# A change to a kernel

A Trainium2 kernel in raw Bass. Each change is traced through the code before it is run; then its result is given, and at the end why.

## The inputs

From the reference program:

~~~python
D_MODEL = 1024
BATCH = 1
SEQ = 256
DEPTH = 2
N_EVEN = (DEPTH + 1) // 2
N_ODD = DEPTH // 2
D_A = D_MODEL // 2
D_B = D_MODEL // 2
CONV_A = 31
CONV_B = 3
D_IN_EVEN = 2 * D_A + 3 * D_B
D_RNN = D_MODEL
RNN_BLOCK = 256
RNN_HEADS = D_RNN // RNN_BLOCK
CONV_C = 4
LRU_C = 8.0
N_EXPERTS = 16
N_EXPERT_GROUPS = 4
EXPERTS_PER_GROUP = N_EXPERTS // N_EXPERT_GROUPS
TOP_K = 2
D_EXPERT = D_MODEL
MOE_BLOCK = 128
LN_EPS = 1e-5
ALPHA = (2.0 * DEPTH) ** 0.25
BETA = (8.0 * DEPTH) ** -0.25
HEAD_DIM = 64
A_HEADS = 4
IDX_HEADS = 8
IDX_DIM = 64
DSA_TOPK_MAX = 256
DSA_IDX_SCALE = (IDX_HEADS ** -0.5) * (IDX_DIM ** -0.5)
B_HEADS = 4
MOBA_BLOCK = 256
MOBA_TOPK = 3
MOBA_Q_CHUNK = 64
C_HEADS = 8
Q_BLOCK = 128
D_FF = 2816
ROPE_THETA = 10000.0
RMS_EPS = 1e-6
A_WIDTH = A_HEADS * HEAD_DIM
B_WIDTH = B_HEADS * HEAD_DIM
C_WIDTH = C_HEADS * HEAD_DIM
MIX_WIDTH = A_WIDTH + B_WIDTH + C_WIDTH
IN_WIDTH = sum(IN_SIZES)
_drawn_inputs = setup_inputs
def setup_inputs(seed=0):
    out = dict(first_inputs(seed))
    for name, value in second_inputs(seed + 1).items():
        if name != "x":
            out[name + "_2"] = value
    return out
def setup_inputs(seed=0):
    import zlib
    import numpy as np
    out = dict(_drawn_inputs(seed))
    spreads = {}
    factors = {'even_a_ln_g': 2.682,
     'even_a_ln_b': 2.754,
     'odd_b_gate_a': 7.209,
     'odd_b_gate_x': 6.414,
     'a_q_norm_2': 6.952,
     'a_k_norm_2': 7.623,
     'b_q_norm_2': 7.714,
     'b_k_norm_2': 7.604,
     'c_q_norm_2': 6.119,
     'c_k_norm_2': 6.311}
    for name, (base, spread) in spreads.items():
        noise = np.random.default_rng([zlib.crc32(name.encode()), seed]).standard_normal(out[name].shape)
        drawn = base * np.exp(spread * noise) if base else spread * noise
        out[name] = __import__('jax').numpy.asarray(drawn.astype(out[name].dtype))
    for name, factor in factors.items():
        out[name] = (out[name] * factor).astype(out[name].dtype)
    return out
~~~

## The kernel

This version passes the check below. Parts that the changes do not touch are left out, as marked.

~~~python
from contextlib import ExitStack
import concourse.bass as bass
from concourse import mybir
ALU = mybir.AluOpType
ACT = mybir.ActivationFunctionType
AX = mybir.AxisListType.X
F32 = mybir.dt.float32
F32R = mybir.dt.float32r
I32 = mybir.dt.int32
P = 128
SEQ = 256
TB = SEQ // P
D = 1024
KC = D // P
SLOT = 2048
RAW_SLOTS = 6
SPLIT_SLOTS = 3
AHEAD = 3
DEPTH = 2
ALPHA = (2.0 * DEPTH) ** 0.25
LN_EPS = 1e-5
RMS_EPS = 1e-6
# ... lines 23 to 33 left out
CAP = 64
# ... lines 35 to 37 left out
MOE_OWN = 6
# ... lines 39 to 44 left out
D_FF = 2816
FF_COLS = 256
FF_GROUPS = D_FF // FF_COLS
FF_CHUNKS = 3 * FF_GROUPS
X_LAYERS = 5
HD = 64
IN_WIDTH = 3792
IN_COLS = 474
IN_GROUPS = IN_WIDTH // IN_COLS
AQ, AK, AV, IQ, IK, IW, BQ, BK, BV, CQ, CK, CV, CF, CG = (
    0, 256, 320, 384, 896, 960, 968, 1224, 1480, 1736, 2248, 2760, 3272, 3280)
NORM_REGIONS = ((AQ, 5), (BQ, 8), (CQ, 16))
NORM_FIRST = (0, 5, 13)
# ... lines 58 to 71 left out
C_ODD_OUT = C_GATES + 2
C_LAYERS = C_ODD_OUT + KC
C_FFN1 = 0
C_MIX_IN = C_FFN1 + FF_CHUNKS
C_MIX_OUT = C_MIX_IN + 2 * IN_GROUPS
C_FFN2 = C_MIX_OUT + KC
LAYER_CHUNKS = C_FFN2 + FF_CHUNKS
# ... lines 79 to 88 left out
        VEC_AT[_name] = _at
        _at += _rows
# ... lines 91 to 97 stand in the diff
        return self + (-n)
    def times(self, m):
        return N(self.base * m, *[(r, k * m) for r, k in self.terms])
# ... lines 101 to 116 left out
def build_program(nc, A, out):
    ctx = ExitStack()
    with ctx:
        base = (nc.sbuf_base + 63) // 64 * 64
        place = [base]
        def at(name, shape, dt=F32):
            cols = 1
            for s in shape[1:]:
                cols *= s
            t = nc.alloc_sbuf_tensor_at(name, shape, dt, offset=place[0])
            place[0] += (cols * 4 + 31) // 32 * 32
            assert place[0] <= nc.sbuf_usable_end, name
            return t
        def sem(name):
            return ctx.enter_context(nc.semaphore(name))
        raw = [at(f"raw{i}", [P, SLOT]) for i in range(RAW_SLOTS)]
        split_base = place[0]
        w_hi = [at(f"w_hi{i}", [P, SLOT], F32R) for i in range(SPLIT_SLOTS)]
        w_lo = [at(f"w_lo{i}", [P, SLOT], F32R) for i in range(SPLIT_SLOTS)]
        x = at("x", [P, TB, D])
        xt_base = place[0]
        xT_hi = at("xT_hi", [P, KC, SEQ], F32R)
        xT_lo = at("xT_lo", [P, KC, SEQ], F32R)
        ident = at("ident", [P, P])
# ... lines 141 to 143 left out
        earlier = at("earlier", [P, 4, 4])
# ... lines 145 to 147 left out
        vecs = at("vecs", [P, VEC_COLS])
# ... lines 149 to 154 left out
        rmeps = at("rmeps", [P, 1])
        onec = at("onec", [P, 1])
# ... lines 157 to 162 stand in the diff
        spt = at("spt", [P, 4, 8])
        head_gain = at("head_gain", [P, 6, HD])
        fb = at("fb", [P, C_HEADS])
        count_i = at("count_i", [P, 1], I32)
# ... lines 167 to 217 left out
        own = [at(f"moe_own{i}", [P, SLOT]) for i in range(MOE_OWN)]
# ... lines 219 to 224 left out
        xn = at("xn", [P, TB, D])
        sg = at("sg", [P, 2, 512])
        hb = at("hb", [P, 512])
        hT_hi = at("hT_hi", [P, 2, 2, SEQ], F32R)
        hT_lo = at("hT_lo", [P, 2, 2, SEQ], F32R)
        place[0] = region
        proj = at("proj", [P, TB, IN_WIDTH])
# ... lines 232 to 253 left out
        QKT_BYTES = 20 * SEQ * 4
        sq = nc.alloc_sbuf_tensor_at("sq", [P, TB, 16 * HD], F32, offset=after_qkt - QKT_BYTES)
        rt_d = nc.alloc_sbuf_tensor_at("rt_d", [P, TB, 9 * HD], F32, offset=after_qkt - QKT_BYTES + 8192)
        rt_p = nc.alloc_sbuf_tensor_at("rt_p", [P, TB, 9 * HD], F32, offset=after_qkt - QKT_BYTES + 12800)
        acc = ctx.enter_context(nc.psum_tensor("acc", [P, 4, 512], F32))
        W = ctx.enter_context(nc.psum_tensor("W", [P, 4, 512], F32))
        landed = [sem(f"landed{i}") for i in range(RAW_SLOTS)]
        hi_ready = sem("hi_ready")
        lo_ready = sem("lo_ready")
        used = sem("used")
# ... lines 264 to 270 left out
        xt_ps, xt_hi_s, xt_lo_s = sem("xt_ps"), sem("xt_hi_s"), sem("xt_lo_s")
        tm_act, tm_dve = sem("tm_act"), sem("tm_dve")
# ... lines 273 to 275 left out
        x_ready = sem("x_ready")
        ev = {n: sem("ev_" + n) for n in ("pad", "sig", "a", "bx", "tp", "tr", "product", "summed", "conv", "back", "mv", "std", "an", "an_ps", "silu", "done")}
        od = {n: sem("od_" + n) for n in ("pad", "tp", "tr", "xc", "hi", "lo", "gates", "ri", "nla", "exp", "m2", "sqrt", "h", "out_hi", "done", "sp", "sp2")}
        rt = {n: sem("rt_" + n) for n in ("logitsT", "logits_sb", "logits", "max", "exp", "chosen", "ranks", "counts", "ready")}
# ... lines 280 to 286 stand in the diff
        ov = [{n: sem(f"ov{i}_" + n) for n in ("landed", "free", "tensor", "scalar", "vector")} for i in range(DEPTH)]
        stored = sem("stored")
        block = ctx.enter_context(nc.Block())
        def slot_of(c):
            return c.base % RAW_SLOTS
        def split_slot(c):
            return c.base % SPLIT_SLOTS
# ... lines 294 to 305 left out
        def ov_done(o, step, k):
# ... lines 307 to 315 stand in the diff
            w = heads * HD
            src = proj[:, :, src_at:src_at + w].rearrange("p b (h d) -> p b h d", d=HD)
# ... lines 318 to 328 left out
        def _(sp):
# ... lines 330 to 340 left out
            def projection(c0, w, groups, n, first=0, after_moe=None):
                for j in range(first, groups):
                    for half in range(2):
                        i = 2 * j + half
                        load(c0 + i, rows(w, 512 * half, 4, n * j, n), (4, n),
                             None if after_moe is None or i >= RAW_SLOTS else (after_moe, i))
            def out_projection(c0, w, order=range(KC)):
                for i, k in enumerate(order):
                    load(c0 + i, rows(w, k * P, 1, 0, D), (1, D))
# ... lines 350 to 370 left out
            def more_rounds(layer, crowd):
                o = ov[layer]
                with crowd:
                    with sp.Fori(0, ROUNDS - 1) as r:
                        with sp.Fori(0, NE) as e:
                            for i, name in enumerate(("moe_w1", "moe_w3", "moe_w2")):
                                w = A[name][layer, bass.ds(e, 1)].rearrange("a k n -> (a k) n")
                                for kc in range(KC):
                                    sp.wait_ge(o["free"], N(KC * i + kc + 1, (r, 24 * NE), (e, 24)).v)
                                    pair = w[256 * (kc // 2):256 * (kc // 2 + 1), :].rearrange("(p k) n -> p k n", k=2)
                                    sp.dma_start(ov_raw, pair[:, kc % 2, :]).then_inc(o["landed"], 16)
            def ffn(c0, l, which):
                wg = A[f"ffn{which}_w_gate_2"][bass.ds(l, 1)].rearrange("a k n -> (a k) n")
                wu = A[f"ffn{which}_w_up_2"][bass.ds(l, 1)].rearrange("a k n -> (a k) n")
                wd = A[f"ffn{which}_w_down_2"][bass.ds(l, 1)].rearrange("a k n -> (a k) n")
                def up(w, c, j):
# ... lines 387 to 393 stand in the diff
                    load(c, src, (2, D))
# ... lines 395 to 398 left out
                for j in range(2):
# ... lines 400 to 405 left out
                    up(wu, c + 1, j + 1)
# ... lines 407 to 414 stand in the diff
                    for t in range(2):
# ... lines 416 to 427 left out
            for i, name in enumerate(("odd_w_gate_a", "odd_w_gate_x")):
                src = A[name].rearrange("a h (c p) j -> p (a h c) j", p=P)
# ... lines 430 to 436 stand in the diff
                w_out = A["w_out_2"][bass.ds(l, 1)].rearrange("a k n -> (a k) n")
# ... lines 438 to 446 stand in the diff
            def load_ln(i):
                which, layer = 1 + i % 2, i // 2
                pool.dma_start(lng[:], A[f"ln{which}_g"][layer].partition_broadcast(P)).then_inc(ln_in, 16)
# ... lines 450 to 496 left out
            layer_norm(0)
# ... lines 498 to 504 stand in the diff
                    pool.dma_start(head_gain[:, i, :], src).then_inc(mx["in"], 16)
                src = A["forget_bias_2"][bass.ds(l, 1)].rearrange("a d -> (a d)").partition_broadcast(P)
                pool.dma_start(fb[:], src).then_inc(mx["in"], 16)
# ... lines 508 to 512 left out
        def _(act):
            s = nc.scalar
            def split(c, cols=SLOT, after_moe=None):
                if after_moe is not None:
                    act.wait_ge(moe_used, MOE_LAYER * (after_moe + 1))
                act.wait_ge(landed[slot_of(c)], landed_count(c).v)
# ... lines 519 to 533 stand in the diff
                    split(c0 + (2 * j + AHEAD), n_after(c0 + (2 * j + AHEAD)))
                    act.wait_ge(used, (c0 + (2 * j + 2)).v)
                    s.activation(dst[:, 0, n * j:n * (j + 1)], W[:, (2 * j) % 4, 0:n], ACT.Copy).then_inc(tm_act, 1)
                    split(c0 + (2 * j + 1 + AHEAD), n_after(c0 + (2 * j + 1 + AHEAD)))
# ... lines 538 to 544 left out
            def layer_norm(i, c_next=None):
# ... lines 546 to 548 left out
                s.activation(std[:], mv[:, :, 1], ACT.Sqrt, bias=lneps[:]).then_inc(ln_std, 1)
# ... lines 550 to 557 stand in the diff
            projection(N(C_EVEN_IN), u_even, EVEN_IN // 512, 512)
# ... lines 559 to 599 left out
            def out_projection(c0):
                for k in range(KC):
                    split(c0 + (k + AHEAD), n_after(c0 + (k + AHEAD)) if k + AHEAD < KC else SLOT)
# ... lines 603 to 641 left out
            def more_rounds(layer):
                o = ov[layer]
                with act.Fori(0, ROUNDS - 1) as r:
                    with act.Fori(0, NE) as e:
                        k = N(0, (r, NE), (e, 1))
                        act.wait_ge(*ov_done(o, "gathered", k))
                        s.activation(xe[0][:, :, 0:CAP], W[:, 3, :].rearrange("p (k t) -> p k t", t=CAP), ACT.Copy).then_inc(o["scalar"], 1)
                        act.wait_ge(*ov_done(o, "turned", k))
                        s.activation(pickT[:], W[:, 2, 0:SEQ], ACT.Copy)
                        s.activation(gslot[:], W[:, 2, SEQ:SEQ + 1], ACT.Copy)
                        act.drain().then_inc(o["scalar"], 1)
                        act.wait_ge(o["free"], (k.times(24) + (KC + 1)).v)
                        s.activation(gated[:], W[:, 0, :], ACT.Silu).then_inc(o["scalar"], 1)
                        act.wait_ge(o["free"], (k.times(24) + (3 * KC + 1)).v)
                        s.activation(Y[:], W[:, 2, :], ACT.Copy, scale=gslot[:]).then_inc(o["scalar"], 1)
# ... lines 657 to 698 left out
            tail(N(C_ODD_OUT), 2)
# ... lines 700 to 716 stand in the diff
                    s.activation(sg[:, parity, :], W[:, 2 * parity, :], ACT.Silu).then_inc(ff["sg"], 1)
                split(c0 + 3)
# ... lines 719 to 727 left out
                for t in range(2):
                    for k in range(3):
                        i = 2 + 3 * (FF_GROUPS - 3 + t) + k
                        if i + AHEAD < FF_CHUNKS or not last:
# ... lines 732 to 747 stand in the diff
                        heads = slice(NORM_FIRST[r], NORM_FIRST[r] + n)
                        if j == NORM_GROUP[r] + 1:
                            act.wait_ge(mx["ss"], (lay.times(3) + (r + 1)).v)
# ... lines 751 to 776 left out
                for u in range(8):
# ... lines 778 to 780 left out
                    for h in range(4):
                        s.activation(Sb[:, u % 2, h, 0:n], Sb[:, u % 2, h, 0:n], ACT.Exp, bias=amax[:, u, h:h + 1],
                                     accum_out=asum[:, u, h:h + 1])
                    act.drain().then_inc(mx["p"], 1)
                    act.wait_ge(mx["t"], (lay.times(8) + (u + 1)).v)
# ... lines 786 to 806 stand in the diff
            v = nc.vector
            def rest(c, cols=SLOT):
                dve.wait_ge(hi_ready, (c + 1).v)
                v.tensor_tensor(w_lo[split_slot(c)][:, 0:cols], raw[slot_of(c)][:, 0:cols],
                                w_hi[split_slot(c)][:, 0:cols].bitcast(F32), ALU.subtract).then_inc(lo_ready, 1)
            def n_after(c):
                for a in (C_EVEN_OUT, C_ODD_OUT):
# ... lines 814 to 831 stand in the diff
                    rest(c0 + (2 * j + AHEAD), n_after(c0 + (2 * j + AHEAD)))
                    dve.wait_ge(used, (c0 + (2 * j + 2)).v)
                    v.tensor_copy(dst[:, 1, n * j:n * (j + 1)], W[:, (2 * j + 1) % 4, 0:n]).then_inc(tm_dve, 1)
                    rest(c0 + (2 * j + 1 + AHEAD), n_after(c0 + (2 * j + 1 + AHEAD)))
# ... lines 836 to 838 left out
            def layer_norm(i, ready, count):
# ... lines 840 to 865 left out
                v.drain()
# ... lines 867 to 872 stand in the diff
            v.memset(rmeps[:], RMS_EPS)
            v.memset(onec[:], 1.0)
# ... lines 875 to 1112 left out
            remainder(1, "out_hi", "done")
            tail(N(C_ODD_OUT), 2)
# ... lines 1115 to 1137 stand in the diff
                    dve.wait_ge(ff["sg"], n.v)
                    v.tensor_tensor(hb[:], W[:, 2 * parity + 1, :], sg[:, parity, :], ALU.mult)
                    v.drain().then_inc(ff["h"], 1)
                    hi, lo = (t[:, parity].rearrange("p a t -> p (a t)") for t in (hT_hi, hT_lo))
# ... lines 1142 to 1155 left out
                for t in range(2):
                    for k in range(3):
                        i = 2 + 3 * (FF_GROUPS - 3 + t) + k
                        if i + AHEAD < FF_CHUNKS or not last:
# ... lines 1160 to 1166 stand in the diff
                def head_sums(r):
                    n = NORM_REGIONS[r][1]
# ... lines 1169 to 1190 left out
                for j in range(IN_GROUPS):
# ... lines 1192 to 1195 left out
                            v.tensor_scalar(head_gain[:, i, :], head_gain[:, i, :], QK_SCALE, None, ALU.mult)
                    for r in range(3):
# ... lines 1198 to 1204 stand in the diff
                        dve.wait_ge(tm_act, N(9 + j, (l, IN_GROUPS)).v)
# ... lines 1206 to 1273 left out
                for u in range(8):
# ... lines 1275 to 1289 left out
                    if u < 6:
                        best_keys(u // 3, *((0, 3), (3, 6), (6, 8))[u % 3])
                        if u % 3 == 2:
# ... lines 1293 to 1317 stand in the diff
            def transposes(call, src, waits, first=None):
                def turn(q, b):
                    for kk in range(2):
                        k = 2 * q + kk
                        last = t.transpose(W[:, q, kk * SEQ + b * P:kk * SEQ + (b + 1) * P], src[:, b, k * P:(k + 1) * P], ident[:])
                    return last
                if first is not None:
                    pe.wait_ge(*first)
                    for q in range(4):
                        turn(q, 0)
                for sm, n in waits:
                    pe.wait_ge(sm, n)
                for q in range(4):
                    if first is None:
                        turn(q, 0)
# ... lines 1333 to 1345 stand in the diff
                        if half == 0 and j >= 2:
                            pe.wait_ge(tm_act, (before + (j - 1)).v)
                            pe.wait_ge(tm_dve, (before + (j - 1)).v)
                        hi, lo = w_hi[split_slot(c)], w_lo[split_slot(c)]
                        for k in range(4):
# ... lines 1351 to 1353 left out
                            for b in range(TB):
                                tok = slice(b * P, (b + 1) * P)
# ... lines 1356 to 1382 stand in the diff
            pe.wait_ge(consts, 1)
# ... lines 1384 to 1566 left out
            for h in range(RNN_HEADS):
                if h % 2 == 0:
                    pe.wait_ge(od["lo"], h // 2 + 1)
                for jc in range(2):
# ... lines 1571 to 1573 left out
                    for part, c in enumerate((ga, gx)):
                        for ic in range(2):
                            cols = slice((2 * h + ic) * 256 + jc * P, (2 * h + ic) * 256 + (jc + 1) * P)
                            last = exact(W[:, i % 4, part * SEQ:(part + 1) * SEQ], w_hi[split_slot(c)][:, cols], w_lo[split_slot(c)][:, cols],
                                         xT_hi[:, 2 * h + ic, :], xT_lo[:, 2 * h + ic, :], ic == 0, ic == 1)
                    last.then_inc(od["gates"], 1)
# ... lines 1580 to 1605 stand in the diff
                    up(c, 2 * (1 - j_par))
                    up(c + 1, 2 * (1 - j_par) + 1)
                    down(c + 2, j_par, n, first, False)
                group(c0 + 2, 0, h0 + 1, True)
                group(c0 + 5, 1, h0 + 2, False)
# ... lines 1611 to 1620 stand in the diff
                        pe.wait_ge(mx["qkd"], (lay + 1).times(2).v)
# ... lines 1622 to 1663 left out
                for u in range(8):
# ... lines 1665 to 1685 left out
                                            start=(kb == 0), stop=(kb == b))
# ... lines 1687 to 1703 stand in the diff
    import numpy as np
# ... lines 1705 to 1709 left out
    for name, a in {**inputs, "rope_cos": cos, "rope_sin": sin}.items():
        a = np.ascontiguousarray(a)
        arrays[f"in_{name}"] = a
        A[name] = nc.dram_tensor(f"in_{name}", a.shape, mybir.dt.from_np(a.dtype), kind="ExternalInput").ap()
# ... lines 1714 to 1717 left out
~~~

## The check

Each version is built for the chip and then run in the instruction-level simulator with its race detector on. The run must end, and the outputs must be finite and agree with the reference within bounds. A version can fail by a data race, a semaphore race, a deadlock, NaN or inf, wrong values, a read of memory that it has not written, or a refusal by the build. The simulator fills memory that was never written with NaN and refuses most reads of bytes that still belong to an earlier tile. The race detector takes semaphore waits and drains, with what follows from them, as order. Queue order serves between TensorE's matmuls and transposes, except in the row-tile case below; on another engine it does not order a compute instruction's write after an earlier compute instruction's read, whatever the distance. It also counts as data races, when nothing orders them, two engines on one PSUM bank and 32-partition quadrant, reads included; two matmuls from different row tiles of one tiling mode into one bank and quadrant; and two Pool instructions in which different Q7 cores both read or both write the same 16 partitions, the cores being counted from each operand's start partition. A wait on an engine's compute instruction covers its earlier compute instructions. Most reads of SBUF or PSUM bytes last written under another tensor's name are refused, padding included.

## Change 1, to the kernel above

~~~diff
--- before.py
+++ after.py
@@ -91,7 +91,8 @@
 VEC_COLS = _at
 class N:
     def __init__(self, base, *terms):
-        self.base, self.terms = base, terms
+        self.base = base + sum(r * k for r, k in terms if isinstance(r, int))
+        self.terms = tuple((r, k) for r, k in terms if not isinstance(r, int))
     def __add__(self, n):
         return N(self.base + n, *self.terms)
     def __sub__(self, n):
@@ -157,6 +158,7 @@
         stats = at("stats", [P, TB, 2, 6])
         mv = at("mv", [P, TB, 2])
         std = at("std", [P, TB])
+        squares = at("squares", [P, 4])
         rstd = at("rstd", [P, TB])
         nmr = at("nmr", [P, TB])
         sp8 = at("sp8", [P, 8])
@@ -280,7 +282,7 @@
         me = {n: sem("me_" + n) for n in ("pick", "ga", "xe", "pt", "pte", "sg", "h", "tr", "hT", "y", "sc")}
         moe_landed = [sem(f"moe_landed{i}") for i in range(MOE_SLOTS)]
         moe_used = sem("moe_used")
-        rm = {n: sem("rm_" + n) for n in ("ssa", "ssd", "std", "rs", "xa", "xd")}
+        rm = {n: sem("rm_" + n) for n in ("ssd", "std", "rs", "xa", "xd", "acc0", "x0", "x1a")}
         ff = {n: sem("ff_" + n) for n in ("sg", "h", "hT")}
         mx = {n: sem("mx_" + n) for n in ("in", "sq", "ss", "std", "ng", "qkp", "qkd", "dup", "qkt", "qkta", "qktd", "is", "relu",
                                           "bias", "z", "e", "ln", "nlf", "s", "sb", "p", "t", "te", "o", "at", "x", "cg", "ib")}
@@ -307,9 +309,19 @@
             engine = next(n for n, steps in OV_STEPS.items() if step in steps)
             steps = OV_STEPS[engine]
             return o[engine], (k.times(len(steps)) + (steps.index(step) + 1)).v
-        def crowded(eng, layer, later=0):
+        def crowded(eng, layer):
             eng.wait_ge(rt["ready"], layer + 1)
-            return eng.If(eng.value_load(count_i[0:1, 0:1], min_val=0, max_val=SEQ) > later * SEQ + CAP)
+            return eng.If(eng.value_load(count_i[0:1, 0:1], min_val=0, max_val=SEQ) > CAP)
+        def turned_already(call):
+            if call.base < 4:
+                return 4 * call.base
+            l, i = divmod(call.base - 4, 4)
+            return 16 + 28 * l + (0, 8, 16, 20)[i]
+        def root_count(call):
+            l, i = divmod(call.base, 3)
+            return 5 * l + (1, 3, 4)[i]
+        def turned_block(b, kc):
+            return (W, acc)[b][:, kc // 2, P * (kc % 2):P * (kc % 2 + 1)]
         def vec(name, i):
             return vecs[:, VEC_AT[name] + i:VEC_AT[name] + i + 1]
         def rotate(eng, src_at, dst_at, heads, scratch):
@@ -387,7 +399,7 @@
                     src = w[:, bass.ds(j * FF_COLS, FF_COLS)].rearrange("(k p) n -> p k n", p=P)
                     load(c, src, (KC, FF_COLS))
                 def first_after_moe(i):
-                    if which == 1:
+                    if which == 1 and l == 0:
                         sp.wait_ge(moe_used, raw_freed(1, i))
                 def down(c, j):
                     src = wd[bass.ds(j * FF_COLS, FF_COLS), :].rearrange("(k p) n -> p k n", p=P)
@@ -407,8 +419,8 @@
                     if j == 0:
                         first_after_moe(4)
                     down(c + 2, j)
-                    if j == 0 and which == 1:
-                        more_rounds(1, crowded(sp, 1, l))
+                    if j == 0 and which == 1 and l == 0:
+                        more_rounds(1, crowded(sp, 1))
                     if j == 0:
                         first_after_moe(5)
                 with sp.Fori(1, (FF_GROUPS - 1) // 2) as i:
@@ -430,7 +442,7 @@
                 load(N(C_GATES + i), src, (8, 256))
             out_projection(N(C_ODD_OUT), A["odd_w_out"][0])
             moe(1, C_ODD_OUT + KC, (od["done"], 2))
-            with sp.Fori(0, DEPTH) as l:
+            for l in range(DEPTH):
                 c0 = N(C_LAYERS).plus(l, LAYER_CHUNKS)
                 ffn(c0 + C_FFN1, l, 1)
                 w_in = A["w_in_2"][bass.ds(l, 1)].rearrange("a k n -> (a k) n")
@@ -438,9 +450,12 @@
                 projection(c0 + C_MIX_IN, w_in, IN_GROUPS, IN_COLS)
                 out_projection(c0 + C_MIX_OUT, w_out)
                 ffn(c0 + C_FFN2, l, 2)
+            rows_out = out.rearrange("a (b p) d -> p (a b) d", p=P)
+            sp.wait_ge(rm["x0"], 1 + 3 * DEPTH)
+            sp.dma_start(rows_out[:, 0, :], x[:, 0, :]).then_inc(stored, 16)
             sp.wait_ge(x_ready, X_LAYERS + 3 * DEPTH)
-            sp.dma_start(out.rearrange("a (b p) d -> p (a b) d", p=P), x[:]).then_inc(stored, 16)
-            sp.wait_ge(stored, 16)
+            sp.dma_start(rows_out[:, 1, :], x[:, 1, :]).then_inc(stored, 16)
+            sp.wait_ge(stored, 32)
         @block.gpsimd
         def _(pool):
             g = nc.gpsimd
@@ -498,7 +513,7 @@
             layer_norm(1)
             layer_norm(2)
             layer_norm(3)
-            with pool.Fori(0, DEPTH) as l:
+            for l in range(DEPTH):
                 pool.wait_ge(x_ready, (N(X_LAYERS - 1, (l, 3))).v)
                 for i, name in enumerate(("a_q_norm_2", "a_k_norm_2", "b_q_norm_2", "b_k_norm_2", "c_q_norm_2", "c_k_norm_2")):
                     src = A[name][bass.ds(l, 1)].rearrange("a d -> (a d)").partition_broadcast(P)
@@ -519,15 +534,15 @@
                 if c.terms or c.base >= SPLIT_SLOTS:
                     act.wait_ge(used, (c - (SPLIT_SLOTS - 1)).v)
                 s.activation(w_hi[split_slot(c)][:, 0:cols], raw[slot_of(c)][:, 0:cols], ACT.Copy).then_inc(hi_ready, 1)
-            def transposed(call, gain=None):
+            def transposed(call):
                 for q in range(4):
-                    act.wait_ge(xt_ps, (call.times(4) + (q + 1)).v)
-                    if gain is None:
-                        last = s.activation(xT_hi[:, 2 * q:2 * q + 2, :].rearrange("p a t -> p (a t)"), W[:, q, :], ACT.Copy)
-                    else:
-                        for kk in range(2):
-                            last = s.activation(xT_hi[:, 2 * q + kk, :], W[:, q, kk * SEQ:(kk + 1) * SEQ], ACT.Copy,
-                                                scale=gain(2 * q + kk))
+                    act.wait_ge(xt_ps, turned_already(call) + q + 1)
+                    s.activation(xT_hi[:, 2 * q:2 * q + 2, :].rearrange("p a t -> p (a t)"), W[:, q, :], ACT.Copy).then_inc(xt_hi_s, 1)
+            def turned(call, gain, b, pairs=range(4)):
+                for q in pairs:
+                    act.wait_ge(xt_ps, turned_already(call) + 4 * b + q + 1)
+                    for kc in (2 * q, 2 * q + 1):
+                        last = s.activation(xT_hi[:, kc, b * P:(b + 1) * P], turned_block(b, kc), ACT.Copy, scale=gain(kc))
                     last.then_inc(xt_hi_s, 1)
             def projection(c0, dst, groups, n):
                 for j in range(groups):
@@ -550,8 +565,8 @@
                 act.wait_ge(ln_rs, i + 1)
                 s.activation(x[:, 1, :], x[:, 1, :], ACT.Identity, bias=nmr[:, 1:2], scale=rstd[:, 1:2]).then_inc(ln_x1a, 1)
                 if c_next is not None:
-                    split(N(c_next + 1), after_moe=i // 2)
-                    split(N(c_next + 2), after_moe=i // 2)
+                    for k in range(1, AHEAD - 1 if c_next == C_LAYERS else AHEAD):
+                        split(N(c_next + k), after_moe=i // 2)
             transposed(N(0))
             for c in range(AHEAD):
                 split(N(c))
@@ -700,17 +715,34 @@
             layer_norm(2)
             experts(1)
             layer_norm(3, C_LAYERS)
-            def rms(call):
+            def rms(call, at0, gain):
+                own = slice(0, 512)
+                s.activation(std[:, 0:1], onec[:], ACT.Sqrt)
+                act.wait_ge(rm["x0"], (call + 1).v)
+                s.activation(xn[:, 0, own], x[:, 0, own], ACT.Square, scale=D ** -0.5, accum_out=squares[:, 0:1])
+                act.drain()
+                act.wait_ge(rm["ssd"], at0.times(2).v + 1)
+                s.activation(std[:, 0:1], squares[:, 0:1], ACT.Sqrt, bias=squares[:, 1:2]).then_inc(rm["std"], 1)
+                act.wait_ge(rm["rs"], root_count(call))
+                s.activation(xn[:, 0, :], x[:, 0, :], ACT.Copy, scale=rstd[:, 0:1]).then_inc(rm["xa"], 1)
+                act.wait_ge(rm["x1a"], (call + 1).v)
+                s.activation(xn[:, 1, own], x[:, 1, own], ACT.Square, scale=D ** -0.5, accum_out=squares[:, 2:3])
+                act.drain()
+                xt = N(call.base + call.base // 3 + 4)
+                turned(xt, gain, 0, range(2))
+                act.wait_ge(rm["ssd"], at0.times(2).v + 2)
+                s.activation(std[:, 1:2], squares[:, 2:3], ACT.Sqrt, bias=squares[:, 3:4]).then_inc(rm["std"], 1)
+                turned(xt, gain, 0, range(2, 4))
+                turned(xt, gain, 1)
+            def mean_squares(call):
                 act.wait_ge(x_ready, (call + X_LAYERS).v)
-                s.activation(xn[:, 0, :], x[:, 0, :], ACT.Square, accum_out=std[:, 0:1])
-                act.drain().then_inc(rm["ssa"], 1)
-                act.wait_ge(rm["ssd"], (call + 1).v)
-                s.activation(std[:], std[:], ACT.Sqrt, bias=rmeps[:], scale=1.0 / D).then_inc(rm["std"], 1)
-                act.wait_ge(rm["rs"], (call + 1).v)
-                s.activation(xn[:, 0, :], x[:, 0, :], ACT.Copy, scale=rstd[:, 0:1]).then_inc(rm["xa"], 1)
+                for b in range(TB):
+                    s.activation(sq[:, b, :], x[:, b, :], ACT.Square, scale=D ** -0.5, accum_out=squares[:, b:b + 1])
+                act.drain()
+                s.activation(std[:], squares[:, 0:TB], ACT.Sqrt, bias=rmeps[:]).then_inc(rm["std"], 1)
             def gain_of(name, l):
                 a = VEC_AT[name]
-                return lambda k: vecs[:, bass.ds(l * KC + (a + k), 1)]
+                return lambda k: vecs[:, l * KC + a + k:l * KC + a + k + 1]
             def ffn(c0, last):
                 def silu(parity, consumed):
                     act.wait_ge(used, consumed.v)
@@ -732,16 +764,16 @@
                             split(c0 + (i + AHEAD))
                         if k == 0:
                             silu(1 - t, c0 + (i + 1))
-                if not last:
-                    split(c0 + (FF_CHUNKS - 1 + AHEAD))
             def mixer(l, c0):
                 lay = N(0, (l, 1))
                 c = c0 + C_MIX_IN
                 for j in range(IN_GROUPS):
                     split(c + (2 * j + 3), 4 * IN_COLS if 2 * j + 3 < 16 else D)
                     act.wait_ge(used, (c + (2 * j + 2)).v)
+                    if j == 0:
+                        act.wait_ge(rm["rs"], root_count(N(1, (l, 3))))
                     s.activation(proj[:, 0, IN_COLS * j:IN_COLS * (j + 1)], W[:, (2 * j) % 4, 0:IN_COLS],
-                                 ACT.Copy).then_inc(tm_act, 1)
+                                 ACT.Copy, scale=rstd[:, 0:1]).then_inc(tm_act, 1)
                     split(c + (2 * j + 4), 4 * IN_COLS if 2 * j + 4 < 16 else D)
                     for r in range(3):
                         at0, n = NORM_REGIONS[r]
@@ -786,21 +818,23 @@
                     s.activation(PT[:, :, 0:n], acc[:, 0:b + 1, :].rearrange("p a (h k) -> p (a h) k", k=n),
                                  ACT.Copy).then_inc(mx["te"], 1)
                 transposed(N(6, (l, 4)))
-                for k in range(KC):
+                for k in range(KC - 1):
                     split(c0 + (C_MIX_OUT + k + AHEAD), D if k + AHEAD < KC else SLOT)
-            with act.Fori(0, DEPTH) as l:
+            for l in range(DEPTH):
                 c0 = N(C_LAYERS).plus(l, LAYER_CHUNKS)
-                rms(N(0, (l, 3)))
-                transposed(N(4, (l, 4)), gain_of("ffn1_norm_2", l))
+                rms(N(0, (l, 3)), N(0, (l, 2)), gain_of("ffn1_norm_2", l))
+                split(c0 + (AHEAD - 1))
                 ffn(c0 + C_FFN1, False)
-                rms(N(1, (l, 3)))
-                transposed(N(5, (l, 4)), gain_of("mix_norm_2", l))
+                for b in range(TB):
+                    turned(N(5, (l, 4)), gain_of("mix_norm_2", l), b)
+                split(c0 + (C_FFN1 + FF_CHUNKS - 1 + AHEAD))
+                mean_squares(N(1, (l, 3)))
                 mixer(l, c0)
-                rms(N(2, (l, 3)))
-                transposed(N(7, (l, 4)), gain_of("ffn2_norm_2", l))
+                rms(N(2, (l, 3)), N(1, (l, 2)), gain_of("ffn2_norm_2", l))
+                split(c0 + (C_MIX_OUT + KC - 1 + AHEAD))
                 ffn(c0 + C_FFN2, True)
-                with act.If(l < DEPTH - 1):
-                    for k in range(AHEAD):
+                if l < DEPTH - 1:
+                    for k in range(AHEAD - 1):
                         split(c0 + (LAYER_CHUNKS + k))
         @block.vector
         def _(dve):
@@ -814,18 +848,19 @@
                     if a <= c.base < a + KC:
                         return D
                 return SLOT
-            def transposed(call, gain=None):
+            def transposed(call):
                 for q in range(4):
-                    dve.wait_ge(xt_hi_s, (call.times(4) + (q + 1)).v)
+                    dve.wait_ge(xt_hi_s, turned_already(call) + q + 1)
                     hi = xT_hi[:, 2 * q:2 * q + 2, :].rearrange("p a t -> p (a t)").bitcast(F32)
                     lo = xT_lo[:, 2 * q:2 * q + 2, :].rearrange("p a t -> p (a t)")
-                    if gain is None:
-                        last = v.tensor_tensor(lo, W[:, q, :], hi, ALU.subtract)
-                    else:
-                        for kk in range(2):
-                            cols = slice(kk * SEQ, (kk + 1) * SEQ)
-                            last = v.scalar_tensor_tensor(lo[:, cols], W[:, q, cols], gain(2 * q + kk), hi[:, cols],
-                                                          ALU.mult, ALU.subtract)
+                    v.tensor_tensor(lo, W[:, q, :], hi, ALU.subtract).then_inc(xt_lo_s, 1)
+            def turned(call, gain, b, pairs=range(4)):
+                for q in pairs:
+                    dve.wait_ge(xt_hi_s, turned_already(call) + 4 * b + q + 1)
+                    for kc in (2 * q, 2 * q + 1):
+                        tok = slice(b * P, (b + 1) * P)
+                        last = v.scalar_tensor_tensor(xT_lo[:, kc, tok], turned_block(b, kc), gain(kc), xT_hi[:, kc, tok].bitcast(F32),
+                                                      ALU.mult, ALU.subtract)
                     last.then_inc(xt_lo_s, 1)
             def projection(c0, dst, groups, n):
                 for j in range(groups):
@@ -867,6 +902,9 @@
                 v.tensor_tensor(x[:, 1, 512:], x[:, 1, 512:], lnb[:, 512:], ALU.add)
                 v.drain()
                 dve.wait_ge(ln_x1, i + 1)
+                if i == 3:
+                    dve.sem_inc(rm["x0"], 1)
+                    dve.sem_inc(rm["x1a"], 1)
                 dve.sem_inc(x_ready, 1)
             v.memset(zeros[:].bitcast(F32), 0.0)
             v.memset(lneps[:], LN_EPS)
@@ -1115,23 +1153,43 @@
             layer_norm(2, used, C_ODD_OUT + KC)
             experts(1)
             layer_norm(3, me["sc"], 2 * NE)
-            def rms(call):
-                dve.wait_ge(x_ready, (call + X_LAYERS).v)
-                v.tensor_tensor_reduce(xn[:, 1, :], x[:, 1, :], x[:, 1, :], 1.0, 0.0, ALU.mult, ALU.add, std[:, 1:2])
+            def add_first(call, scale):
+                dve.wait_ge(rm["acc0"], call.v)
+                v.scalar_tensor_tensor(x[:, 0, :], acc[:, 0:2, :].rearrange("p a n -> p (a n)"), scale, x[:, 0, :], ALU.mult, ALU.add)
+                v.drain().then_inc(rm["x0"], 1)
+            def add_second(count, scale):
+                dve.wait_ge(used, count.v)
+                v.scalar_tensor_tensor(x[:, 1, 0:512], acc[:, 2, :], scale, x[:, 1, 0:512], ALU.mult, ALU.add)
+                v.drain().then_inc(rm["x1a"], 1)
+                v.scalar_tensor_tensor(x[:, 1, 512:], acc[:, 3, :], scale, x[:, 1, 512:], ALU.mult, ALU.add)
+                v.drain().then_inc(x_ready, 1)
+            def square_half(b):
+                v.tensor_tensor_reduce(xn[:, b, 512:], x[:, b, 512:], x[:, b, 512:], 1.0 / D, RMS_EPS, ALU.mult, ALU.add,
+                                       squares[:, 2 * b + 1:2 * b + 2])
                 v.drain().then_inc(rm["ssd"], 1)
-                dve.wait_ge(rm["std"], (call + 1).v)
-                v.reciprocal(rstd[:], std[:])
+            def reciprocal_root(count, blocks):
+                dve.wait_ge(rm["std"], count)
+                v.reciprocal(rstd[:, blocks], std[:, blocks])
                 v.drain().then_inc(rm["rs"], 1)
+            def rms(call, gain, second=None, between=None):
+                if second is None:
+                    dve.wait_ge(x_ready, (call + X_LAYERS).v)
+                square_half(0)
+                reciprocal_root(root_count(call), slice(0, 1))
+                if second is not None:
+                    second()
+                square_half(1)
+                xt = N(call.base + call.base // 3 + 4)
+                turned(xt, gain, 0, range(1))
+                reciprocal_root(root_count(call) + 1, slice(1, 2))
                 v.tensor_scalar(xn[:, 1, :], x[:, 1, :], rstd[:, 1:2], None, ALU.mult).then_inc(rm["xd"], 1)
-            def add_to_x(count, scale):
-                dve.wait_ge(used, count.v)
-                for b in range(TB):
-                    v.scalar_tensor_tensor(x[:, b, :], acc[:, 2 * b:2 * b + 2, :].rearrange("p a n -> p (a n)"), scale,
-                                           x[:, b, :], ALU.mult, ALU.add)
-                v.drain().then_inc(x_ready, 1)
+                if between is not None:
+                    between()
+                turned(xt, gain, 0, range(1, 4))
+                turned(xt, gain, 1)
             def gain_of(name, l):
                 a = VEC_AT[name]
-                return lambda k: vecs[:, bass.ds(l * KC + (a + k), 1)]
+                return lambda k: vecs[:, l * KC + a + k:l * KC + a + k + 1]
             def ffn(c0, sg0, last):
                 def hidden(parity, consumed, n):
                     dve.wait_ge(used, consumed.v)
@@ -1160,7 +1218,6 @@
                             rest(c0 + (i + AHEAD))
                         if k == 1:
                             hidden(1 - t, c0 + (i + 1), sg0 + (FF_GROUPS - 1 + t))
-                add_to_x(c0 + FF_CHUNKS, 0.5)
             def mixer(l, c0):
                 lay = N(0, (l, 1))
                 c = c0 + C_MIX_IN
@@ -1198,7 +1255,8 @@
                         if j == NORM_GROUP[r] + 1:
                             head_sums(r)
                     dve.wait_ge(used, (c + (2 * j + 2)).v)
-                    v.tensor_copy(proj[:, 1, IN_COLS * j:IN_COLS * (j + 1)], W[:, (2 * j + 1) % 4, 0:IN_COLS]).then_inc(tm_dve, 1)
+                    v.tensor_scalar(proj[:, 1, IN_COLS * j:IN_COLS * (j + 1)], W[:, (2 * j + 1) % 4, 0:IN_COLS], rstd[:, 1:2], None,
+                                    ALU.mult).then_inc(tm_dve, 1)
                     rest(c + (2 * j + 4), 4 * IN_COLS if 2 * j + 4 < 16 else D)
                     if j == INDEX_GROUP + 1:
                         v.drain()
@@ -1293,25 +1351,34 @@
                             chosen_bias(u // 3)
                 finish(7)
                 transposed(N(6, (l, 4)))
-                for k in range(KC - 1):
+                for k in range(KC - 2):
                     rest(c0 + (C_MIX_OUT + k + AHEAD), D if k + AHEAD < KC else SLOT)
-                add_to_x(c0 + (C_MIX_OUT + KC), 1.0)
-            with dve.Fori(0, DEPTH) as l:
+            for l in range(DEPTH):
                 c0 = N(C_LAYERS).plus(l, LAYER_CHUNKS)
-                rms(N(0, (l, 3)))
-                rest(c0)
+                if l == 0:
+                    rms(N(0), gain_of("ffn1_norm_2", l), between=lambda: rest(c0))
                 rest(c0 + 1)
-                transposed(N(4, (l, 4)), gain_of("ffn1_norm_2", l))
                 rest(c0 + 2)
                 ffn(c0 + C_FFN1, N(0, (l, 2 * FF_GROUPS)), False)
-                rms(N(1, (l, 3)))
+                add_first(N(1, (l, 3)), 0.5)
+                turned(N(5, (l, 4)), gain_of("mix_norm_2", l), 0)
+                add_second(c0 + (C_FFN1 + FF_CHUNKS), 0.5)
+                turned(N(5, (l, 4)), gain_of("mix_norm_2", l), 1)
                 rest(c0 + (C_FFN1 + FF_CHUNKS - 1 + AHEAD))
-                transposed(N(5, (l, 4)), gain_of("mix_norm_2", l))
+                reciprocal_root(root_count(N(1, (l, 3))), slice(0, TB))
                 mixer(l, c0)
-                rms(N(2, (l, 3)))
+                add_first(N(2, (l, 3)), 1.0)
+                rms(N(2, (l, 3)), gain_of("ffn2_norm_2", l), lambda: add_second(c0 + (C_MIX_OUT + KC), 1.0))
+                rest(c0 + (C_MIX_OUT + KC - 2 + AHEAD))
                 rest(c0 + (C_MIX_OUT + KC - 1 + AHEAD))
-                transposed(N(7, (l, 4)), gain_of("ffn2_norm_2", l))
                 ffn(c0 + C_FFN2, N(FF_GROUPS, (l, 2 * FF_GROUPS)), True)
+                if l < DEPTH - 1:
+                    rest(c0 + LAYER_CHUNKS)
+                add_first(N(3, (l, 3)), 0.5)
+                if l < DEPTH - 1:
+                    rms(N(3, (l, 3)), gain_of("ffn1_norm_2", l + 1), lambda: add_second(c0 + LAYER_CHUNKS, 0.5))
+                else:
+                    add_second(c0 + LAYER_CHUNKS, 0.5)
         @block.tensor
         def _(pe):
             t = nc.tensor
@@ -1333,13 +1400,39 @@
                     turn(q, 1).then_inc(xt_ps, 1)
             def wait_xT(call, kc=KC - 1):
                 if kc % 2 == 0 or kc == KC - 1:
-                    pe.wait_ge(xt_lo_s, (call.times(4) + max(kc // 2 + 1, 2)).v)
+                    pe.wait_ge(xt_lo_s, turned_already(call) + max(kc // 2 + 1, 2))
+            def turn_block(call, b, src, ready):
+                pe.wait_ge(*ready)
+                for q in range(4):
+                    for kc in (2 * q, 2 * q + 1):
+                        last = t.transpose(turned_block(b, kc), src[:, b, kc * P:(kc + 1) * P], ident[:])
+                    last.then_inc(xt_ps, 1)
+            def wait_block(call, b, kc):
+                if kc % 2 == 0:
+                    pe.wait_ge(xt_lo_s, turned_already(call) + 4 * b + kc // 2 + 1)
             def exact(out, a_hi, a_lo, b_hi, b_lo, first, last):
                 t.matmul(out, a_hi, b_hi, start=first, stop=False)
                 t.matmul(out, a_hi, b_lo, start=False, stop=False)
                 return t.matmul(out, a_lo, b_hi, start=False, stop=last)
-            def projection(c0, groups, n, before, call):
-                for j in range(groups):
+            def projection(c0, groups, n, before, call, second=None):
+                if second is not None:
+                    def block(half, b):
+                        c = c0 + half
+                        pe.wait_ge(lo_ready, (c + 1).v)
+                        hi, lo = w_hi[split_slot(c)], w_lo[split_slot(c)]
+                        for k in range(4):
+                            kc = 4 * half + k
+                            wait_block(call, b, kc)
+                            tok = slice(b * P, (b + 1) * P)
+                            last = exact(W[:, b, 0:n], xT_hi[:, kc, tok], xT_lo[:, kc, tok],
+                                         hi[:, k * n:(k + 1) * n], lo[:, k * n:(k + 1) * n], kc == 0, kc == KC - 1)
+                        return last
+                    block(0, 0)
+                    second()
+                    block(1, 0)
+                    block(0, 1).then_inc(used, 1)
+                    block(1, 1).then_inc(used, 1)
+                for j in range(0 if second is None else 1, groups):
                     for half in range(2):
                         c = c0 + (2 * j + half)
                         pe.wait_ge(lo_ready, (c + 1).v)
@@ -1356,27 +1449,32 @@
                                 last = exact(W[:, (2 * j + b) % 4, 0:n], xT_hi[:, kc, tok], xT_lo[:, kc, tok],
                                              hi[:, k * n:(k + 1) * n], lo[:, k * n:(k + 1) * n], kc == 0, kc == KC - 1)
                         last.then_inc(used, 1)
-            def into_acc(c, kn, a_hi, a_lo, first, final):
+            def into_acc(c, kn, a_hi, a_lo, first, final, ends=False, midway=None):
                 pe.wait_ge(lo_ready, (c + 1).v)
                 hi, lo = w_hi[split_slot(c)], w_lo[split_slot(c)]
-                for k in range(kn):
-                    for b in range(TB):
-                        tok = slice(b * P, (b + 1) * P)
-                        st, sp_ = first and k == 0, final and k == kn - 1
-                        for n in range(2):
-                            cols = slice(k * D + 512 * n, k * D + 512 * (n + 1))
-                            t.matmul(acc[:, 2 * b + n, :], a_hi(k)[:, tok], hi[:, cols], start=st, stop=False)
-                            t.matmul(acc[:, 2 * b + n, :], a_hi(k)[:, tok], lo[:, cols], start=False, stop=False)
-                        for n in range(2):
-                            cols = slice(k * D + 512 * n, k * D + 512 * (n + 1))
-                            last = t.matmul(acc[:, 2 * b + n, :], a_lo(k)[:, tok], hi[:, cols], start=False, stop=sp_)
+                steps = [(k, b) for b in range(TB) for k in range(kn)] if final else [(k, b) for k in range(kn) for b in range(TB)]
+                for k, b in steps:
+                    tok = slice(b * P, (b + 1) * P)
+                    st, sp_ = first and k == 0, final and k == kn - 1
+                    for n in range(2):
+                        cols = slice(k * D + 512 * n, k * D + 512 * (n + 1))
+                        t.matmul(acc[:, 2 * b + n, :], a_hi(k)[:, tok], hi[:, cols], start=st, stop=False)
+                        t.matmul(acc[:, 2 * b + n, :], a_hi(k)[:, tok], lo[:, cols], start=False, stop=False)
+                    for n in range(2):
+                        cols = slice(k * D + 512 * n, k * D + 512 * (n + 1))
+                        last = t.matmul(acc[:, 2 * b + n, :], a_lo(k)[:, tok], hi[:, cols], start=False, stop=sp_)
+                    if ends and (k, b) == (kn - 1, 0):
+                        last.then_inc(rm["acc0"], 1)
+                    if midway is not None and (k, b) == (0, 1):
+                        midway()
                 last.then_inc(used, 1)
-            def out_projection(c0, halves=()):
+            def out_projection(c0, halves=(), ends=False):
                 for kc in range(KC):
                     if kc % 4 == 0:
                         for sm in halves:
                             pe.wait_ge(sm, kc // 4 + 1)
-                    into_acc(c0 + kc, 1, lambda k: xT_hi[:, kc, :], lambda k: xT_lo[:, kc, :], kc == 0, kc == KC - 1)
+                    into_acc(c0 + kc, 1, lambda k: xT_hi[:, kc, :], lambda k: xT_lo[:, kc, :], kc == 0, kc == KC - 1,
+                             ends and kc == KC - 1)
             pe.wait_ge(ident_ok, 1)
             transposes(N(0), x, ((x_ready, 1),))
             projection(N(C_EVEN_IN), EVEN_IN // 512, 512, N(0), N(0))
@@ -1580,26 +1678,39 @@
             pe.drain().then_inc(used, 2)
             out_projection(N(C_ODD_OUT), [od["done"]])
             experts(1)
-            def ffn(c0, h0, call):
-                def up(c, bank, first=False):
+            def ffn(c0, h0, call, norm_count, midway=None):
+                def up(c, bank):
                     pe.wait_ge(lo_ready, (c + 1).v)
                     hi, lo = w_hi[split_slot(c)], w_lo[split_slot(c)]
                     for f in range(2):
                         for kc in range(KC):
-                            if first and f == 0:
-                                wait_xT(call, kc)
                             cols = slice(kc * FF_COLS + f * P, kc * FF_COLS + (f + 1) * P)
                             last = exact_w(W[:, bank, f * SEQ:(f + 1) * SEQ], hi[:, cols], lo[:, cols], kc)
                     last.then_inc(used, 1)
-                def exact_w(out, hi, lo, kc):
-                    t.matmul(out, hi, xT_hi[:, kc, :], start=(kc == 0), stop=False)
-                    t.matmul(out, hi, xT_lo[:, kc, :], start=False, stop=False)
-                    return t.matmul(out, lo, xT_hi[:, kc, :], start=False, stop=(kc == KC - 1))
-                def down(c, parity, n, first, final):
+                def up_block(c, bank, b):
+                    pe.wait_ge(lo_ready, (c + 1).v)
+                    hi, lo = w_hi[split_slot(c)], w_lo[split_slot(c)]
+                    for f in range(2):
+                        for kc in range(KC):
+                            if f == 0:
+                                wait_block(call, b, kc)
+                            cols = slice(kc * FF_COLS + f * P, kc * FF_COLS + (f + 1) * P)
+                            last = exact_w(W[:, bank, f * SEQ + b * P:f * SEQ + (b + 1) * P], hi[:, cols], lo[:, cols], kc,
+                                           slice(b * P, (b + 1) * P))
+                    return last
+                def exact_w(out, hi, lo, kc, tok=slice(0, SEQ)):
+                    t.matmul(out, hi, xT_hi[:, kc, tok], start=(kc == 0), stop=False)
+                    t.matmul(out, hi, xT_lo[:, kc, tok], start=False, stop=False)
+                    return t.matmul(out, lo, xT_hi[:, kc, tok], start=False, stop=(kc == KC - 1))
+                def down(c, parity, n, first, final, midway=None):
                     pe.wait_ge(ff["hT"], n.v)
-                    into_acc(c, 2, lambda k: hT_hi[:, parity, k, :], lambda k: hT_lo[:, parity, k, :], first, final)
-                up(c0, 0, True)
-                up(c0 + 1, 1)
+                    into_acc(c, 2, lambda k: hT_hi[:, parity, k, :], lambda k: hT_lo[:, parity, k, :], first, final, final, midway)
+                turn_block(call, 0, xn, (rm["xa"], norm_count))
+                up_block(c0, 0, 0)
+                turn_block(call, 1, xn, (rm["xd"], norm_count))
+                up_block(c0 + 1, 1, 0)
+                up_block(c0, 0, 1).then_inc(used, 1)
+                up_block(c0 + 1, 1, 1).then_inc(used, 1)
                 first = True
                 def group(c, j_par, n, first):
                     pe.wait_ge(ff["h"], n.v)
@@ -1611,10 +1722,11 @@
                 with pe.Fori(0, (FF_GROUPS - 3) // 2) as i:
                     for p in range(2):
                         group((c0 + (8 + 3 * p)).plus(i, 6), p, (h0 + (3 + p)).plus(i, 2), False)
-                down(c0 + (FF_CHUNKS - 1), 0, h0 + FF_GROUPS, False, True)
+                down(c0 + (FF_CHUNKS - 1), 0, h0 + FF_GROUPS, False, True, midway)
             def mixer(l, c0):
                 lay = N(0, (l, 1))
-                projection(c0 + C_MIX_IN, IN_GROUPS, IN_COLS, N(9, (l, IN_GROUPS)), N(5, (l, 4)))
+                projection(c0 + C_MIX_IN, IN_GROUPS, IN_COLS, N(9, (l, IN_GROUPS)), N(5, (l, 4)),
+                           lambda: turn_block(N(5, (l, 4)), 1, x, (x_ready, N(X_LAYERS + 1, (l, 3)).v)))
                 pe.wait_ge(mx["dup"], (lay + 1).v)
                 for i in range(10):
                     if i == 6:
@@ -1687,17 +1799,13 @@
                     last.then_inc(mx["o"], 1)
                 transposes(N(6, (l, 4)), attn, ((mx["at"], (lay + 1).times(8).v), (mx["cg"], (lay + 1).v)))
                 wait_xT(N(6, (l, 4)))
-                out_projection(c0 + C_MIX_OUT)
-            with pe.Fori(0, DEPTH) as l:
+                out_projection(c0 + C_MIX_OUT, ends=True)
+            for l in range(DEPTH):
                 c0 = N(C_LAYERS).plus(l, LAYER_CHUNKS)
-                def norm(call):
-                    transposes(N(4 + call, (l, 4)), xn, ((rm["xd"], N(min(call, 2) + 1, (l, 3)).v),), (rm["xa"], N(min(call, 2) + 1, (l, 3)).v))
-                norm(0)
-                ffn(c0 + C_FFN1, N(0, (l, 2 * FF_GROUPS)), N(4, (l, 4)))
-                norm(1)
+                ffn(c0 + C_FFN1, N(0, (l, 2 * FF_GROUPS)), N(4, (l, 4)), 2 * l + 1,
+                    lambda: turn_block(N(5, (l, 4)), 0, x, (rm["x0"], N(2, (l, 3)).v)))
                 mixer(l, c0)
-                norm(3)
-                ffn(c0 + C_FFN2, N(FF_GROUPS, (l, 2 * FF_GROUPS)), N(7, (l, 4)))
+                ffn(c0 + C_FFN2, N(FF_GROUPS, (l, 2 * FF_GROUPS)), N(7, (l, 4)), 2 * l + 2)
 SMALL_LOADS = 4 + sum(len(names) for names in VEC_SETS)
 _OUT = (1, SEQ, D)
 def kernel(**inputs):
~~~

### Trace

1. Hunks in order.
 - `N.__init__` folds integer loop terms into `base`.
 - New SBUF tensor `squares` [P,4]. Semaphore `ssa` goes, and `acc0`, `x0`, `x1a` come.
 - New helpers: `turned_already`, `root_count`, `turned_block` (token block 0 in `W`, block 1 in `acc`).
 - SP: `Fori` over layers becomes `range`, and the output is stored in two halves. Pool: same loop change.
 - ACT: `transposed` loses its gain, and `turned` (per token block) is new. `rms` is rewritten and `mean_squares` is new, using `sq`. `proj` is scaled by `rstd`. Several splits move.
 - DVE: matching `turned`, `add_first`, `add_second`, `square_half`, `reciprocal_root`, `rms`. Several rests move.
 - PE: `turn_block`, `wait_block`, a block-wise first group in `projection`, `into_acc` ordered by token block when final, `up_block`, a `midway` hook.

2. Folding `N`. Is slot arithmetic still right when `base` carries 90 per layer? LAYER_CHUNKS = 33+16+8+33 = 90, and 90 % 6 = 0 and 90 % 3 = 0, so `slot_of` and `split_slot` give the same slots. `landed_count` is in left-out lines.

3. `turned_already`. PE transposes add to `xt_ps`: calls 0 to 3 add 4 each (16). Call 4 (ffn1) adds 8 (24), call 5 (mix) adds 8 (32), call 6 (attention) adds 4 (36), call 7 (ffn2) adds 8 (44). The offsets `(0, 8, 16, 20)` with 28 per layer match: 16, 24, 32, 36, then 44 for call 8.

4. `rs`, `std` and `ssd` counts. Each layer raises `rs` five times: rms 2, mean 1, rms 2. `root_count` gives 1, 3, 4, then 6, 8, 9, which agrees. `ssd` waits are `2*at0+1` and `+2` with at0 = 0, 1, 2, 3, giving 1 to 8. These agree.

5. `x0`, `x1a`, `acc0`, `x_ready`. Layer norm 3 makes `x0` and `x1a` 1. Each `add_first` and `add_second` adds one, so ACT's `(call + 1)` waits of 1, 3, 4, 6 are right, and SP's `1 + 3 * DEPTH` = 7 is the last. `acc0` rises three times a layer, against waits 1, 2, 3 and 4, 5, 6. `x_ready` reaches 11 at the end.

6. `squares`, `std` and `xn` in `rms(0)`. ACT fills `squares` columns 0 and 2 by `accum_out`, with a drain after each. DVE fills columns 1 and 3, drained into `ssd`, before the `Sqrt` reads its bias. Could ACT's full-row `xn[:, 0, :]` copy collide with DVE's scratch write to `xn[:, 0, 512:]`? ACT has waited on `ssd` first. Could DVE's `xn[:, 1, :]` write collide with ACT's square? DVE waits `std` + 1, issued after ACT's drain.

7. Final `down`. With `final`, steps run (0,0),(1,0),(0,1),(1,1), so `acc0` fires when banks 0 and 1 of `acc` are finished while PE goes on in banks 2 and 3. DVE reads only `acc[:, 0:2, :]`, so no bank is shared. `midway` then writes `W` banks 0 to 3. Their earlier readers (silu, hidden) end before `ff["hT"]`, on which `down` waited.

8. Mixer's first group. `block(0, 0)` overwrites W bank 0 after `wait_block` has seen DVE finish pair 0. `turn_block` for block 1 into `acc` waits `x_ready` = 6, after `add_second` drained its reads of banks 2 and 3. `block(0, 1)` reuses chunk c0, and `used` rises only there, so its slot is kept. No cycle: DVE makes `x_ready` before its `turned` for block 1.

9. Split and rest counts. ACT splits `C_MIX_OUT`+3 to +9 in the mixer and +10 after `rms`. DVE rests +3 to +8 in the mixer, then +9 and +10. Each chunk appears once, in order.

10. The call number inside the new `rms`. ACT has `xt = N(call.base + call.base // 3 + 4)`, and DVE has the same. PE uses `N(4, (l, 4))` for ffn1 and `N(7, (l, 4))` for ffn2. Do they agree?
 - call 0: 0+0+4 = 4, right.
 - call 2 (ffn2, layer 0): 2+0+4 = 6, while PE's is 7.
 - call 3 (ffn1, layer 1): 3+1+4 = 8, right.
 - call 5 (ffn2, layer 1): 5+1+4 = 10, while PE's is 11.
 Number 6 is the attention transpose, between mix and ffn2, which the division does not count until call 3.

11. Consequence at call 2. `turned_already(N(6))` is 32, so ACT's block 0 waits are `xt_ps` >= 33, 34, 35, 36. The attention transposes already brought `xt_ps` to 36, and ACT itself waited for that in `transposed(N(6, (l, 4)))`. All four pass at once.
 PE's `turn_block(call, 0, xn, (rm["xa"], norm_count))` with norm_count = 2 starts after ACT's `xn[:, 0, :]` copy raises `xa`, and writes `W[:, 0..3, 0:256]`, raising `xt_ps` to 37..40.

12. Does something else order ACT's read of W after those writes? After `xa`, ACT waits only `x1a` (DVE's `add_second`, behind `used` for the out projection, earlier in PE's queue than the transposes), squares half a row, drains, and runs `turned(xt, gain, 0, range(2))`. The later `ssd` wait comes from `square_half(1)`, which has no edge from `turn_block` either. Nothing links ACT's read of `turned_block(0, kc)` to PE's write of the same W bank. The Trainium skill's PSUM page says such a TensorE write beside a ScalarE read of one bank and quadrant is not arbitrated and raises a collision.

13. DVE follows: `xt_hi_s` >= 33 is also already met by the attention call, so its `scalar_tensor_tensor` reads W and `xT_hi` without waiting for ACT's new write. For block 1, ACT's waits 37..40 are met by PE's block 0 transposes, while PE writes `acc` later. `xT_hi` is then read by DVE unordered as well.

14. Could it hang instead? The increments still total eight on each semaphore, and PE's `wait_block` asks `xt_lo_s` >= 37 and up, which eight increments from 36 supply. No wait is starved.

15. Could an earlier failure come first? Layer 0's ffn1 uses call 4 correctly, and the mixer passes `N(5, (l, 4))` and `N(6, (l, 4))` explicitly. The first faulty place is ffn2 of layer 0, and it does not depend on timing, since no ordering edge exists. Wrong values would follow too, but the race detector meets the unordered PSUM accesses on W first. The forecast is a data race.

Verdict before the run: it fails with a data race (chance of passing: 3 in 100).

### Result

The version failed with a data race.

~~~text
PsumBankConflict: PSUM bank conflict (core 0): Activation READ(W) and the earlier PE WRITE(W) both use PSUM bank 4, partitions 0-31, and nothing orders them: the earlier instruction is PE instruction #5378 and engine Activation is only synchronized with PE instructions through #5376.
Prior Instruction I-12198 :  PE Matmult out=[dt.float32@W_set+128:[[2048, 128], [1, 128]]] in=[dt.float32@ident_64_set:[[128, 128], [1, 128]], dt.float32@xn_151_set+128:[[2048, 128], [1, 128]]] start_tensor_calc=True stop_tensor_calc=True is_transpose=True tile_size=(128, 128) tile_position=(0, 0)  update:S[xt_ps]++1
Current Instruction I-3170 : ACT Activation wait:S[xt_ps]>=33 out=[dt.float32r@xT_hi_62_set:[[2048, 128], [1, 128]]] in=[dt.float32@W_set:[[2048, 128], [1, 128]], 0, dt.float32@vecs_72_set+244:[[260, 128], [1, 1]], 0] func=ActivationFunctionType.Copy 
~~~

## Trying a fix

Steps 10 to 12 found it: call 2 gives `xt` 6, so ACT's `xt_ps` >= 33 is already met and its `W` read races PE #5378's transpose of `xn`. ACT and DVE both need 4, 7, 8, 11 for calls 0, 2, 3, 5; `(call.base + 1) // 3` supplies them.

~~~diff
--- before.py
+++ after.py
@@ -729,5 +729,5 @@
                 s.activation(xn[:, 1, own], x[:, 1, own], ACT.Square, scale=D ** -0.5, accum_out=squares[:, 2:3])
                 act.drain()
-                xt = N(call.base + call.base // 3 + 4)
+                xt = N(call.base + (call.base + 1) // 3 + 4)
                 turned(xt, gain, 0, range(2))
                 act.wait_ge(rm["ssd"], at0.times(2).v + 2)
@@ -1180,5 +1180,5 @@
                     second()
                 square_half(1)
-                xt = N(call.base + call.base // 3 + 4)
+                xt = N(call.base + (call.base + 1) // 3 + 4)
                 turned(xt, gain, 0, range(1))
                 reciprocal_root(root_count(call) + 1, slice(1, 2))
~~~

Call 2 now waits for `xt_ps` 37 to 44, the eight increments of PE's call 7, and DVE waits for the same counts of `xt_hi_s`. Calls 0 and 3 keep their numbers, and call 5 becomes 11. The stricter waits could expose a cycle, but PE issues block 1's transposes before it needs chunk `c0 + 1`, so none appears. A hidden race in the moved splits or in the second layer remains possible; a pass is likely. Chance of passing: 84 in 100.

The patched version passed the check.

The run confirms that the renumbered `xt` in ACT and DVE, taken together, removes the reported race; the patched version was not run on a chip. It adds no order beyond the waits the change meant to have, and gives up no part of the change. The run did not test DVE's line alone: its `xt_hi_s` waits were never in a message. The forecast's hidden race did not appear.

## Why change 1 failed

The case turns on a rule that the checker's message applies: two engines on one PSUM bank and quadrant need an edge between them, and a wait that older increments already satisfy supplies none. Before the change, ACT, DVE and PE each passed the call number explicitly, `N(7, (l, 4))` for this norm on ACT and DVE, so nothing was derived by division. The Trainium skill's PSUM page says the hardware does not arbitrate such a pair, so a chip could raise the collision error and read wrong data if the two accesses overlap in time; ACT could also read W before the new transposes land (not run).

The trace in hindsight. Steps 10 to 12 decided it, and they hold; the message prints the wait and the W pair, which settles step 12. Step 13's second fault, DVE's waits on `xt_hi_s` from the same number, is not in the message; the patched version corrects it in its own `xt` line. Neither run tests step 14's absence of a hang: the first failed with the race, and the patched version waits for other counts. Step 15's "Wrong values would follow too" was not run. Step 7's claim that the readers of W end before `ff["hT"]` rests partly on left-out lines, and step 2 leaves `landed_count` open for the same reason.

To carry over. When a change lets several engines derive the same cumulative semaphore count from a call number, evaluate each engine's formula at every call, including calls that follow an uncounted one such as the attention transpose here. A number that is too low makes the wait pass on old increments instead of hanging.
